# A change to a kernel

A Trainium2 kernel in Tile for eight cores. Each change is traced through the code before it is run; then its result is given, and at the end why.

## The inputs

From the reference program:

~~~python
D_MODEL = 2048
BATCH = 1
SEQ = 256
DEPTH = 1
DN_HEAD_DIM = 128
DN_HEADS = (D_MODEL // 2) // DN_HEAD_DIM
DN_WIDTH = DN_HEADS * DN_HEAD_DIM
CONV_WIDTH = 4
CHUNK = 64
POOL_WINDOWS = (2, 4, 8, 16)
POOL_GROUPS = len(POOL_WINDOWS)
POOL_WIDTH = D_MODEL - DN_WIDTH
POOL_GROUP_DIM = POOL_WIDTH // POOL_GROUPS
MIX_WIDTH = DN_WIDTH + POOL_WIDTH
IN_COLS = 4 * DN_WIDTH + 2 * DN_HEADS + POOL_WIDTH
N_EXPERTS = 16
N_GROUPS = 4
EXPERTS_PER_GROUP = N_EXPERTS // N_GROUPS
TOP_K = 2
D_EXPERT = 1024
DISPATCH_BLOCK = 128
PLE_DIM = 256
ALPHA = (2.0 * DEPTH) ** 0.25
BETA_INIT = (8.0 * DEPTH) ** -0.25
LN_EPS = 1e-5
RMS_EPS = 1e-6
kernel_name = "hybrid_deltanet_pool_groupmoe_deepnorm"
_drawn_inputs = setup_float32
def setup_float32(seed: int = 0) -> dict:
    key = jax.random.key(0)
    ks = jax.random.split(key, 24)
    f32 = jnp.float32
    nrm = lambda k, shape: jax.random.normal(k, shape, f32)
    dt = jnp.exp(jax.random.uniform(ks[5], (DEPTH, DN_HEADS), f32, math.log(1e-3), math.log(1e-1)))
    return {
        "x": nrm(ks[0], (BATCH, SEQ, D_MODEL)),
        "p": nrm(ks[1], (DEPTH, BATCH, SEQ, PLE_DIM)),
        "w_in": nrm(ks[2], (DEPTH, D_MODEL, IN_COLS)) * D_MODEL ** -0.5,
        "conv_w": nrm(ks[3], (DEPTH, CONV_WIDTH, 3 * DN_WIDTH)) * CONV_WIDTH ** -0.5,
        "a_log": jnp.log(jax.random.uniform(ks[4], (DEPTH, DN_HEADS), f32, 1.0, 16.0)),
        "dt_bias": dt + jnp.log(-jnp.expm1(-dt)),
        "dn_norm_w": 1.0 + 0.02 * nrm(ks[6], (DEPTH, DN_HEAD_DIM)),
        "pool_w": nrm(ks[7], (DEPTH, POOL_GROUPS, POOL_GROUP_DIM, POOL_GROUP_DIM)) * POOL_GROUP_DIM ** -0.5,
        "pool_scale": 1.0 + 0.1 * nrm(ks[8], (DEPTH, POOL_WIDTH)),
        "w_out": nrm(ks[9], (DEPTH, MIX_WIDTH, D_MODEL)) * (MIX_WIDTH ** -0.5 * BETA_INIT),
        "ln1_g": 1.0 + 0.02 * nrm(ks[10], (DEPTH, D_MODEL)),
        "ln1_b": 0.02 * nrm(ks[11], (DEPTH, D_MODEL)),
        "w_router": nrm(ks[12], (D_MODEL, N_EXPERTS)) * D_MODEL ** -0.5,
        "b_router": 0.01 * nrm(ks[13], (N_EXPERTS,)),
        "w_e_gate": nrm(ks[14], (DEPTH, N_EXPERTS, D_MODEL, D_EXPERT)) * D_MODEL ** -0.5,
        "w_e_up": nrm(ks[15], (DEPTH, N_EXPERTS, D_MODEL, D_EXPERT)) * D_MODEL ** -0.5,
        "w_e_down": nrm(ks[16], (DEPTH, N_EXPERTS, D_EXPERT, D_MODEL)) * (D_EXPERT ** -0.5 * BETA_INIT),
        "ln2_g": 1.0 + 0.02 * nrm(ks[17], (DEPTH, D_MODEL)),
        "ln2_b": 0.02 * nrm(ks[18], (DEPTH, D_MODEL)),
        "w_ple_proj": nrm(ks[19], (DEPTH, PLE_DIM, D_MODEL)) * (PLE_DIM ** -0.5 * BETA_INIT),
        "w_ple_gate": nrm(ks[20], (DEPTH, D_MODEL, D_MODEL)) * D_MODEL ** -0.5,
    }
def setup_float32(seed=0):
    import zlib
    import numpy as np
    out = dict(_drawn_inputs(seed))
    spreads = {}
    factors = {'dn_norm_w': 3.555, 'ln2_g': 2.948, 'ln2_b': 2.963}
    for name, (base, spread) in spreads.items():
        noise = np.random.default_rng([zlib.crc32(name.encode()), seed]).standard_normal(out[name].shape)
        drawn = base * np.exp(spread * noise) if base else spread * noise
        out[name] = __import__('jax').numpy.asarray(drawn.astype(out[name].dtype))
    for name, factor in factors.items():
        out[name] = (out[name] * factor).astype(out[name].dtype)
    return out
def setup_inputs():
    return {k: jnp.asarray(v).astype(jnp.bfloat16) for k, v in setup_float32(0).items()}
~~~

## The kernel

This version passes the check below. Parts that the changes do not touch are left out, as marked.

~~~python
import math
import ml_dtypes
import numpy as np
import concourse.bass as bass
import concourse.tile as tile
from concourse import mybir
from concourse.kernels.custom_comms.mesh import tile_mesh_allgather_device
BF = mybir.dt.bfloat16
F32 = mybir.dt.float32
F16 = mybir.dt.float16
I32 = mybir.dt.int32
ALU = mybir.AluOpType
ACT = mybir.ActivationFunctionType
AX = mybir.AxisListType
GROUP = [list(range(8))]
ALPHA = 2.0 ** 0.25
CORES = ("core_a", "core_b", "hbm")
WIN = 64
RING = 14
DEPTH = 4
DBG = None
def input_shard_spec():
# ... lines 23 to 55 left out
def kernel(tc, ins, outs):
# ... lines 57 to 61 left out
    SYNC = mybir.DependencyInfo(mybir.DependencyClass.Sync, mybir.DependencyReason.DATA)
    chain = []
    def wload(o, i):
        ins_ = nc.sync.dma_start(out=o, in_=i)
        if len(chain) >= DEPTH:
            tc.add_manual_dep(ins_.ins, chain[-DEPTH].ins.name, SYNC, reason="limit queued loads")
        chain.append(ins_)
        return ins_
    def dbg(name, ap):
        if DBG is not None:
            DBG(nc, name, ap)
    V, S, G, T = nc.vector, nc.scalar, nc.gpsimd, nc.tensor
    def allgather(o, i, pat):
        tile_mesh_allgather_device(tc, o, i, pat, replica_groups=GROUP)
    cpool_cm = tc.sbuf_pool(name="const", bufs=1)
    wpool_cm = tc.sbuf_pool(name="gu", bufs=1)
    ppool_cm = tc.psum_pool(name="psum", bufs=1)
    with cpool_cm as cp, wpool_cm as wp, ppool_cm as pp:
        def psum(name, shape=(128, 512), dt=F32):
            return pp.tile(list(shape), dt, name=name, tag="ps", bufs=4)
        def ctile(shape, dt, name, tag=None):
            return cp.tile(list(shape), dt, name=name, tag=tag or name)
        apool_cm = tc.sbuf_pool(name="pa", bufs=1)
        with apool_cm as ap_:
            def at(shape, dt, name, tag=None, bufs=1):
                return ap_.tile(list(shape), dt, name=name, tag=tag or name, bufs=bufs)
# ... lines 88 to 104 left out
            def load_head(t):
                for q in range(2):
                    wload(wq4[t][:, 8 * q:8 * q + 8], w_in[:, 8 * q:8 * q + 8, bass.ds(pid * 128 + t * 1024, 128)])
# ... lines 108 to 131 left out
            ones_f = ctile([128, 128], F32, "ones_f")
# ... lines 133 to 146 left out
            for i in range(4):
                t_ = pp.tile([128, 2, 256], F32, name=f"gu_ps{i}")
# ... lines 149 to 171 left out
            lnsl = ctile([128, 4, 256], BF, "lnsl")
# ... lines 173 to 179 left out
            def load_gu(e):
                t_ = wp.tile([128, 2, 16, 128], BF, name=f"guw{e}", tag="guw", bufs=RING)
                for k, nm in enumerate(("w_e_gate", "w_e_up")):
                    for q in range(2):
                        wload(t_[:, k, 8 * q:8 * q + 8].rearrange("p (j t) c -> p j t c", t=2),
                              ins[nm][0, e].rearrange("(j p t) c -> p j t c", j=8, t=2)[:, 4 * q:4 * q + 4])
                guw.append(t_)
            for e in range(RING):
                load_gu(e)
            def warm(n, bank=2):
                for i in range(n):
                    T.matmul(gu_ps[(bank + i) % 4 if n == 8 else bank][:].rearrange("p a b -> p (a b)"), lhsT=wz[:, 0:128], rhs=wz[:], start=True, stop=True)
# ... lines 192 to 211 left out
            PJ = [gu_ps[3][:, 0], gu_ps[0][:, 0], gu_ps[1][:, 0], gu_ps[0][:, 1]]
            PU = [gu_ps[2][:, 0], gu_ps[3][:, 1]]
            def projmm(t, c):
                mm(PJ[t], wq4[t][:, c, :], xT[:, c // 2, c % 2, :], c == 0, c == 15)
            def sigmoid(i, nm, shape=(128, 256)):
                s_ = at(list(shape), F32, nm)
                S.activation(out=s_[:], in_=i, func=ACT.Exp, scale=-1.0)
                S.activation(out=s_[:], in_=s_[:], func=ACT.Ln, bias=1.0)
                S.activation(out=s_[:], in_=s_[:], func=ACT.Exp, scale=-1.0)
                return s_
            CV = {}
            def conv(t):
                y = at([128, 256], F32, f"cv{t}")
                S.mul(out=y[:], in_=PJ[t], mul=cwT[:, 4 * t + 3:4 * t + 4])
                for d in (1, 2, 3):
                    V.scalar_tensor_tensor(out=y[:, d:256], in0=PJ[t][:, 0:256 - d], scalar=cwT[:, 4 * t + 3 - d:4 * t + 4 - d], in1=y[:, d:256], op0=ALU.mult, op1=ALU.add)
                CV[t] = (y, sigmoid(y[:], f"sg{t}"))
            def l2a(t):
                conv(t)
                y, sg = CV[t]
                V.tensor_mul(out=y[:], in0=y[:], in1=sg[:])
                sq = at([128, 256], BF, f"sq{t}")
                V.tensor_mul(out=sq[:], in0=y[:], in1=y[:])
                CV[t] = (y, sg, sq)
            def l2b(t, o):
                y, sg, sq = CV[t]
                pss = psum("pss", (128, 256))
                mm(pss[:], ones_b[:], sq[:], True, True)
                S.activation(out=sg[:], in_=pss[:], func=ACT.Ln, bias=eps6[:, 0:1])
                if t == 0:
                    S.activation(out=sg[:], in_=sg[:], func=ACT.Exp, scale=-0.5, bias=eps6[:, 1:2])
                else:
                    S.activation(out=sg[:], in_=sg[:], func=ACT.Exp, scale=-0.5)
                V.tensor_mul(out=o, in0=y[:], in1=sg[:])
# ... lines 246 to 252 left out
            zs = at([128, 256], F32, "zs")
            u = at([128, 2, 256], F16, "u")
            dT = at([128, 2, 256], F16, "dT")
            y1 = at([128, 2, 256], F16, "y1")
            evp = at([128, 8, 256], F16, "evp", tag="wq2")
            F = []
            def fill(n):
                for _ in range(min(n, len(F))):
                    F.pop(0)()
            def f_v():
                conv(2)
                V.tensor_mul(out=vT[:], in0=CV[2][0][:], in1=CV[2][1][:])
            def f_q():
                l2b(0, qT)
                V.tensor_mul(out=qd1[:], in0=qT[:, 128:256], in1=egB[:])
            def f_aq():
                paq = psum("paq", (128, 2, 128))
                for h in range(2):
                    mm(paq[:, h], kT[:, h * 128:(h + 1) * 128], qT[:, h * 128:(h + 1) * 128], True, True)
                V.tensor_mul(out=aq[:], in0=paq[:], in1=dec[:])
            def umm(h, c):
                mm(PU[h], xT[:, c // 2, c % 2, h * 128:(h + 1) * 128], wu[:, c, :], c == 0, c == 15)
                if c == 15:
                    S.copy(out=u[:, h], in_=PU[h])
            def f_tk():
                ptk = psum("ptk", (128, 4, 128), F16)
                for h in range(2):
                    T.transpose(ptk[:, h], kT[:, h * 128:(h + 1) * 128], id16[:])
                    T.transpose(ptk[:, 2 + h], vT[:, h * 128:(h + 1) * 128], id16[:])
                V.tensor_scalar(out=kdec0[:], in0=ptk[:, 0], scalar1=dec[:, 0, 127:128], scalar2=None, op0=ALU.mult)
                V.tensor_copy(out=vt[:], in_=ptk[:, 2:4])
            def f_z():
                sgz = sigmoid(PJ[3], "sgz")
                V.scalar_tensor_tensor(out=zs[:], in0=PJ[3], scalar=nwf[:, 0:1], in1=sgz[:], op0=ALU.mult, op1=ALU.mult)
            def f_pd():
                pd = psum("pd", (128, 2, 256))
                for k in range(2):
                    mm(pd[:, k, :], u[:, 0, k * 128:(k + 1) * 128], mtab[:, 0, :], True, False)
                    mm(pd[:, k, 128:256], u[:, 1, k * 128:(k + 1) * 128], mtab[:, 1, 128:256], False, True)
                S.copy(out=dT[:], in_=pd[:])
            def f_yp():
                pyp = psum("pyp", (128, 256))
                for k in range(2):
                    mm(pyp[:], pw[:, k], dT[:, k], k == 0, k == 1)
                V.tensor_scalar(out=y1[:, 1], in0=pyp[:], scalar1=nwf[:, 1:2], scalar2=None, op0=ALU.mult)
                allgather(evp[:], y1[:, 1], "R p f -> S p R f")
            def later(f, *args):
                F.append(lambda: f(*args))
            for c in range(16):
                later(projmm, 2, c)
            later(f_v)
            later(f_q)
            for c in range(16):
                later(umm, 0, c)
            later(f_aq)
            for c in range(16):
                later(umm, 1, c)
            later(f_tk)
            for c in range(8):
                later(projmm, 3, c)
            later(f_pd)
            for c in range(8, 16):
                later(projmm, 3, c)
            later(f_z)
            later(f_yp)
            pba = psum("pba", (128, 2, 16))
            for h in range(2):
                for c in range(16):
                    T.matmul(pba[:, h, :], lhsT=xT[:, c // 2, c % 2, h * 128:(h + 1) * 128], rhs=wba[:, c, :], start=(c == 0), stop=(c == 15))
            for c in range(16):
                projmm(1, c)
            ba_all = at([128, 2, 2, 8], F32, "ba_all")
            V.tensor_copy(out=ba_all[:].rearrange("p h a e -> p h (a e)"), in_=pba[:])
            ba = at([128, 2, 2], F32, "ba")
            V.tensor_copy(out=ba[:].unsqueeze(3), in_=ba_all[:, :, :, bass.ds(pid, 1)])
            beta = sigmoid(ba[:, :, 0], "beta", (128, 2))
            ya = at([128, 6, 2], F32, "ya")
            V.tensor_scalar(out=ya[:, 0], in0=ba[:, :, 1], scalar1=dtf[:, 1:2], scalar2=None, op0=ALU.add)
# ... lines 331 to 335 left out
            S.activation(out=ea[:], in_=dtf[:, 0:1], func=ACT.Exp)
            gg = at([128, 2], F32, "gg")
            V.tensor_scalar(out=gg[:], in0=ya[:, 3], scalar1=ea[:, 0:1], scalar2=-1.0, op0=ALU.mult, op1=ALU.mult)
            gbc = at([128, 2, 128], F32, "gbc")
            for h in range(2):
                V.tensor_scalar(out=gbc[:, h], in0=ones_f[:], scalar1=gg[:, h:h + 1], scalar2=None, op0=ALU.mult)
            pgam = psum("pgam", (128, 2))
            T.matmul(pgam[:], lhsT=uinclf[:], rhs=gg[:], start=True, stop=True)
            pgb = psum("pgb", (128, 2, 128))
            for h in range(2):
                T.matmul(pgb[:, h], lhsT=gbc[:, h], rhs=uinclf[:], start=True, stop=True)
            gam = at([128, 2], F32, "gam")
            V.tensor_copy(out=gam[:], in_=pgam[:])
            dec = at([128, 2, 128], F32, "dec")
            for h in range(2):
                V.scalar_tensor_tensor(out=dec[:, h], in0=pgb[:, h], scalar=gam[:, h:h + 1], in1=mneg[:], op0=ALU.subtract, op1=ALU.add)
            S.activation(out=dec[:], in_=dec[:], func=ACT.Exp)
            egB = at([128, 128], F32, "egB")
            S.activation(out=egB[:], in_=pgb[:, 1], func=ACT.Exp)
            neg1 = at([128, 1], F32, "neg1")
            S.activation(out=neg1[:], in_=gam[:, 1:2], func=ACT.Exp)
            V.tensor_scalar(out=neg1[:], in0=neg1[:], scalar1=-1.0, scalar2=None, op0=ALU.mult)
            l2a(1)
            for c in range(16):
                projmm(0, c)
            l2b(1, kT)
            l2a(0)
            pkk = psum("pkk", (128, 2, 128))
            for h in range(2):
                ks = kT[:, h * 128:(h + 1) * 128]
                T.matmul(pkk[:, h], lhsT=ks, rhs=ks, start=True, stop=True)
            fill(10)
            BT = at([128, 2, 128], BF, "BT")
            for h in range(2):
                V.scalar_tensor_tensor(out=BT[:, h], in0=pkk[:, h], scalar=beta[:, h:h + 1], in1=dec[:, h], op0=ALU.mult, op1=ALU.mult)
            def evac(h, o, i):
                if h == 0:
                    V.tensor_copy(out=o, in_=i)
                else:
                    S.copy(out=o, in_=i)
            NT, N1, LT = [], [], []
            for h in range(2):
                nt = at([128, 128], BF, f"NT{h}")
                V.tensor_mul(out=nt[:], in0=BT[:, h], in1=bd8)
                pn = psum("pn", (128, 128), BF)
                T.transpose(pn[:], nt[:], ident)
                n1 = at([128, 128], BF, f"N1{h}")
                evac(h, n1[:], pn[:])
# ... lines 384 to 387 left out
            X, XT = [None, None], [None, None]
            p2s = []
            fill(5)
            for h in range(2):
                p2 = psum("p2", (128, 2, 128))
# ... lines 393 to 396 left out
                p2s.append(n2)
            fill(4)
            for h in range(2):
                n2, n2T = p2s[h][:, 0], p2s[h][:, 1]
                p4 = psum("p4", (128, 4, 128))
                mm(p4[:, 0], n2T, n2, True, True)
                mm(p4[:, 1], n2, n2T, True, True)
                mm(p4[:, 2], ident, ident, True, False)
                mm(p4[:, 2], ident, N1[h][:], False, False)
                mm(p4[:, 2], ident, n2, False, False)
                mm(p4[:, 2], NT[h][:], n2, False, True)
                mm(p4[:, 3], ident, ident, True, False)
                mm(p4[:, 3], ident, NT[h][:], False, False)
                mm(p4[:, 3], ident, n2T, False, False)
                mm(p4[:, 3], n2, NT[h][:], False, True)
                n4 = at([128, 4, 128], BF, f"N4{h}")
                evac(h, n4[:], p4[:])
                p2s[h] = n4
            fill(3)
            for h in range(2):
                n4, n4T, P, PT = (p2s[h][:, k] for k in range(4))
                p8 = psum("p8", (128, 2, 128))
                mm(p8[:, 0], ident, P, True, False)
                mm(p8[:, 0], PT, n4, False, True)
                mm(p8[:, 1], ident, PT, True, False)
                mm(p8[:, 1], n4, PT, False, True)
                xx = at([128, 2, 128], BF, f"X{h}", bufs=2)
                evac(h, xx[:], p8[:])
                X[h] = xx
            for l in range(4):
                fill(5)
                ys = []
                for h in range(2):
                    py = psum("py", (128, 128))
                    mm(py[:], LT[h][:, l], X[h][:, 0], True, True)
                    y = at([128, 128], BF, f"Y{h}", bufs=2)
                    evac(h, y[:], py[:])
                    ys.append(y)
                fill(5)
                for h in range(2):
                    px = psum("px", (128, 2, 128))
                    if l < 3:
                        mm(px[:, 0], ident, X[h][:, 0], True, False)
                        mm(px[:, 0], X[h][:, 1], ys[h][:], False, True)
                    mm(px[:, 1], ident, X[h][:, 1], True, False)
                    mm(px[:, 1], ys[h][:], X[h][:, 1], False, True)
                    xx = at([128, 2, 128], BF, f"X{h}", bufs=2) if l < 3 else at([128, 2, 128], F16, f"XF{h}")
                    if l < 3:
                        evac(h, xx[:], px[:])
                    else:
                        evac(h, xx[:, 1], px[:, 1])
                    X[h] = xx
            fill(100)
            pu = psum("pu", (128, 128))
            mm(pu[:], X[0][:, 1], vt[:, 0], True, True)
            vn0 = at([128, 128], F16, "vn0")
            V.tensor_scalar(out=vn0[:], in0=pu[:], scalar1=beta[:, 0:1], scalar2=None, op0=ALU.mult)
            pS = psum("pS", (128, 128))
            mm(pS[:], kdec0[:], vn0[:], True, True)
            S1 = at([128, 128], F16, "S1")
            V.tensor_copy(out=S1[:], in_=pS[:])
            pks = psum("pks", (128, 128))
            mm(pks[:], kT[:, 128:256], S1[:], True, True)
            po = psum("po", (128, 256))
            mm(po[:, 0:128], vn0[:], aq[:, 0], True, True)
            R1 = at([128, 128], F16, "R1")
            V.scalar_tensor_tensor(out=R1[:], in0=pks[:], scalar=neg1[:, 0:1], in1=vt[:, 1], op0=ALU.mult, op1=ALU.add)
            pu1 = psum("pu1", (128, 128))
            mm(pu1[:], X[1][:, 1], R1[:], True, True)
            vn1 = at([128, 128], F16, "vn1")
            V.tensor_scalar(out=vn1[:], in0=pu1[:], scalar1=beta[:, 1:2], scalar2=None, op0=ALU.mult)
            mm(po[:, 128:256], S1[:], qd1[:], True, False)
            mm(po[:, 128:256], vn1[:], aq[:, 1], False, True)
            osq = at([128, 256], BF, "osq")
            S.activation(out=osq[:], in_=po[:], func=ACT.Square)
            pos_ = psum("pos_", (128, 256))
            mm(pos_[:], ones_b[:], osq[:], True, True)
            ro = at([128, 256], F32, "ro")
            S.activation(out=ro[:], in_=pos_[:], func=ACT.Ln, scale=1.0 / 128, bias=eps6[:, 0:1])
            S.activation(out=ro[:], in_=ro[:], func=ACT.Exp, scale=-0.5)
            V.tensor_mul(out=ro[:], in0=ro[:], in1=zs[:])
            V.tensor_mul(out=y1[:, 0], in0=po[:], in1=ro[:])
            dbg("y1", y1[:])
            evd = at([128, 8, 256], F16, "evd", tag="wq3")
            allgather(evd[:], y1[:, 0], "R p f -> S p R f")
            prt = at([128, 16, 16], F32, "prt")
            g1f = at([128, 2, 16], F32, "g1f")
            V.tensor_copy(out=g1f[:], in_=ln1p[:])
            s16 = at([128, 2, 16], F32, "s16")
            for k in range(2):
                V.tensor_mul(out=prt[:], in0=wr[:], in1=g1f[:, k].unsqueeze(2).to_broadcast([128, 16, 16]))
                V.tensor_reduce(out=s16[:, k], in_=prt[:].rearrange("p j e -> p e j"), axis=AX.X, op=ALU.add)
            pgw = psum("pgw", (128, 2, 16))
            mm(pgw[:], ones_f[:], s16[:], True, True)
            gwm = at([128, 16], F32, "gwm")
            V.tensor_scalar(out=gwm[:], in0=pgw[:, 0], scalar1=1.0 / 2048, scalar2=None, op0=ALU.mult)
            c16 = ctile([128, 16], F32, "c16")
            V.tensor_tensor(out=c16[:], in0=pgw[:, 1], in1=brb[:], op=ALU.add)
            g1sf = at([128, 2], F32, "g1sf")
            V.tensor_copy(out=g1sf[:], in_=g1s[:])
            wc = at([128, 2, 17], F32, "wc")
            V.memset(wc[:], 1.0)
            for k in range(2):
                V.scalar_tensor_tensor(out=wc[:, k, 0:16], in0=wrs[:, k], scalar=g1sf[:, k:k + 1], in1=gwm[:], op0=ALU.mult, op1=ALU.subtract)
            r32 = ctile([128, 2, 256], F32, "r32")
            e2i = ctile([128, 2, 18], F32, "e2i")
            sT = at([128, 2, 256], BF, "sT")
            e2r = ctile([128, 2, 256], BF, "e2r")
            rT = at([128, 2, 256], F32, "rT")
            pmT, pm = gu_ps[1], gu_ps[2]
            def mixT(w, ev, k):
                for R in range(8):
                    T.matmul(pmT[:, k], lhsT=wos[w][:, R, k * 128:(k + 1) * 128], rhs=ev[:, R, :], start=w == 1 and R == 0 and k == 0, stop=w == 0 and R == 7, skip_group_check=True)
            def mix(w, ev, h):
                for R in range(8):
                    T.matmul(pm[:, h], lhsT=ev[:, R, h * 128:(h + 1) * 128], rhs=wos[w][:, R, :], start=w == 1 and R == 0 and h == 0, stop=w == 0 and R == 7, skip_group_check=True)
            for k in range(2):
                mixT(1, evp, k)
            for h in range(2):
                mix(1, evp, h)
            warm(4, 3)
            for k in range(2):
                mixT(0, evd, k)
            for k in range(2):
                V.scalar_tensor_tensor(out=rT[:, k].rearrange("p (a n) -> p a n", a=1), in0=xT[:, bass.ds(pid, 1), k, :], scalar=ALPHA, in1=pmT[:, k].rearrange("p (a n) -> p a n", a=1), op0=ALU.mult, op1=ALU.add)
                S.activation(out=sT[:, k], in_=rT[:, k], func=ACT.Square)
            mix(0, evd, 0)
# ... lines 524 to 527 left out
            for h in range(2):
                for k in range(2):
                    mm(pl[:, h, 0:17], rT[:, k, h * 128:(h + 1) * 128], wc[:, k], k == 0, k == 1)
            mix(0, evd, 1)
            e2done = V.tensor_copy(out=e2i[:], in_=pl[:])
            with tc.issue_after(e2done.ins):
                for h in range(2):
                    V.scalar_tensor_tensor(out=r32[:, h], in0=xs_[:, h], scalar=ALPHA, in1=pm[:, h], op0=ALU.mult, op1=ALU.add)
                V.tensor_copy(out=e2r[:], in_=r32[:])
            dbg("r32", r32[:])
            plg = psum("plg", (128, 2, 2, 8), BF)
            for k in range(2):
                for t in range(2):
                    T.transpose(plg[:, k, t, :], lnrows[:, k, t::2], ident[0:8, 0:8])
            gb1 = ctile([128, 2, 2, 8], F32, "gb1")
            V.tensor_copy(out=gb1[:], in_=plg[:])
            pl2 = psum("pl2", (128, 2, 2, 8), BF)
            for m in range(2):
                for k in range(2):
                    T.transpose(pl2[:, m, k, :], lnrows[:, 2 + m, k * 128:(k + 1) * 128], ident[0:8, 0:8])
            gb2 = ctile([128, 2, 8, 2], BF, "gb2")
            V.tensor_copy(out=gb2[:].rearrange("p k r m -> p m k r"), in_=pl2[:])
            g2f = ctile([128, 2], F32, "g2f")
            V.tensor_copy(out=g2f[:], in_=g2s[:])
            ppT = psum("ppT", (128, 2, 2, 128), BF)
            for h in range(2):
                for k in range(2):
                    T.transpose(ppT[:, k, h], pb_[:, h, k * 128:(k + 1) * 128], ident)
            pT = at([128, 2, 256], BF, "pT")
            S.copy(out=pT[:], in_=ppT[:].rearrange("p k h n -> p k (h n)"))
            hp = ctile([128, 2, 256], F32, "hp")
            for h in range(2):
                ppp = psum("ppp", (128, 256))
                for k in range(2):
                    mm(ppp[:], pT[:, k, h * 128:(h + 1) * 128], wpp[:, k], k == 0, k == 1)
                S.mul(out=hp[:, h], in_=ppp[:], mul=0.5)
            hpb = ctile([128, 2, 256], F32, "hpb")
            for h in range(2):
                V.tensor_tensor(out=hpb[:, h], in0=hp[:, h], in1=lnsl[:, 3], op=ALU.add)
            io = ctile([128, 512], F16, "io")
            G.iota(io[:], [[1, 512]], base=0, channel_multiplier=0, allow_small_or_imprecise_dtypes=True)
            tm = ctile([128, 2, 16], F32, "tm")
            ta = ctile([128, 2, 16], F32, "ta")
            ti = ctile([128, 32], F32, "ti")
            G.iota(ti[:], [[0, 2], [1, 16]], base=0, channel_multiplier=0, allow_small_or_imprecise_dtypes=True)
            tiv = ti[:].rearrange("p (h e) -> p h e", h=2)
            V.tensor_scalar(out=tm[:], in0=tiv, scalar1=-(2.0 ** -21), scalar2=1.0, op0=ALU.mult, op1=ALU.add)
            V.tensor_scalar(out=ta[:], in0=tiv, scalar1=-1e-30, scalar2=16e-30, op0=ALU.mult, op1=ALU.add)
            pat = ctile([128, 32], F32, "pat")
            V.tensor_scalar(out=pat[:], in0=ti[:], scalar1=0.5, scalar2=None, op0=ALU.is_gt)
            warm(7, 3)
        bpool_cm = tc.sbuf_pool(name="pb", bufs=1, reuse_waits="tile")
        dpool_cm = tc.sbuf_pool(name="pdn", bufs=1, reuse_waits="tile")
        with dpool_cm as dp:
          hall = dp.tile([128, 9, 512], BF, name="hall")
          G.memset(hall[:, 8, :], 0.0)
          hidT = dp.tile([128, 768], BF, name="hidT")
          CwT = dp.tile([128, 4, 256], BF, name="CwT")
          ax1 = dp.tile([128, 2, 256], F32, name="ax1")
          axT = dp.tile([128, 2, 256], F32, name="axT")
          with bpool_cm as bp:
            def bt(shape, dt, name):
                return bp.tile(list(shape), dt, name=name)
            evf = ctile([128, 8, 2, 18], F32, "evf")
            allgather(evf[:].rearrange("p r h f -> p r (h f)"), e2i[:].rearrange("p h f -> p (h f)"), "R p f -> S p R f")
            evb = ctile([128, 8, 2, 256], BF, "evb", "x8")
            allgather(evb[:].rearrange("p r h f -> p r (h f)"), e2r[:].rearrange("p h f -> p (h f)"), "R p f -> S p R f")
            sm = bt([128, 2, 18], F32, "sm")
            V.tensor_reduce(out=sm[:], in_=evf[:].rearrange("p r h f -> p h f r"), axis=AX.X, op=ALU.add)
            mu = bt([128, 2], F32, "mu")
            var = bt([128, 2], F32, "var")
# ... lines 599 to 601 left out
            V.tensor_mul(out=var[:], in0=mu[:], in1=mu[:])
            V.scalar_tensor_tensor(out=var[:], in0=sm[:, :, 17], scalar=1.0 / 2048, in1=var[:], op0=ALU.mult, op1=ALU.subtract)
            V.tensor_scalar(out=var[:], in0=var[:], scalar1=0.0, scalar2=None, op0=ALU.max)
            S.activation(out=var[:], in_=var[:], func=ACT.Ln, bias=eps6[:, 2:3])
# ... lines 606 to 608 left out
            for h in range(2):
                V.scalar_tensor_tensor(out=lg[:, h], in0=sm[:, h, 0:16], scalar=rstd[:, h:h + 1], in1=c16[:], op0=ALU.mult, op1=ALU.add)
            dbg("lg", lg[:])
            mx = bt([128, 2], F32, "mx")
            V.tensor_reduce(out=mx[:], in_=lg[:], axis=AX.X, op=ALU.max)
            V.tensor_tensor(out=lg[:], in0=lg[:], in1=mx[:].unsqueeze(2).to_broadcast([128, 2, 16]), op=ALU.subtract)
            ex = bt([128, 2, 16], F32, "ex")
            S.activation(out=ex[:], in_=lg[:], func=ACT.Exp)
# ... lines 617 to 621 left out
            kf = key[:].rearrange("p h g e -> p h (g e)")
            V.tensor_mul(out=kf, in0=ex[:], in1=tm[:])
            V.tensor_tensor(out=kf, in0=kf, in1=ta[:], op=ALU.add)
            m1 = bt([128, 2, 4], F32, "m1")
            m2 = bt([128, 2, 4], F32, "m2")
            k1 = bt([128, 2, 4, 4], F32, "k1")
            k2 = bt([128, 2, 4, 4], F32, "k2")
            key2 = bt([128, 2, 4, 4], F32, "key2")
            b44 = lambda a: a.unsqueeze(3).to_broadcast([128, 2, 4, 4])
            V.tensor_reduce(out=m1[:], in_=key[:], axis=AX.X, op=ALU.max)
            V.tensor_tensor(out=k1[:], in0=key[:], in1=b44(m1[:]), op=ALU.is_equal)
            V.scalar_tensor_tensor(out=key2[:], in0=k1[:], scalar=-4.0, in1=key[:], op0=ALU.mult, op1=ALU.add)
# ... lines 634 to 670 left out
            P = bt([128, 2, 512], BF, "P")
# ... lines 672 to 694 left out
            gsem = tc.alloc_semaphore("gsem")
            xes = {}
            def window(e):
                xe = bp.tile([128, 2, 16, WIN], BF, name="xe", bufs=2)
                for q in range(2):
                    xes["last"] = V.tensor_copy(out=xe[:, q], in_=xg[:, bass.ds(st_v[e + q], 8192)].rearrange("p (c n) -> p c n", n=512)[:, :, 0:WIN])
                xes[e] = xe
            window(0)
            firstx = xes["last"]
            for e in range(0, 16, 2):
# ... lines 705 to 713 left out
                        def over(c, first, lastc):
                            for q in range(2):
                                for k in range(2):
                                    if c is None:
                                        l_, r_ = wz[:, 0:128], wz[:, 0:256 - WIN]
                                    else:
                                        l_ = guw[e + q][:, k].rearrange("p c n -> p (c n)")[:, bass.ds(c * 128, 128)]
                                        r_ = xg[:, bass.ds(st_pe[e + q] + c * 512 + WIN, 256 - WIN)]
                                    mm(gus[q][:, k, WIN:256], l_, r_, first, lastc)
# ... lines 723 to 761 left out
                for q in range(2):
                    h1 = bp.tile([128, 256], F32, name="h1", bufs=2)
# ... lines 764 to 766 left out
          with epool_cm as ep:
            def et(shape, dt, name):
                return ep.tile(list(shape), dt, name=name)
            wds = []
            for e in range(0, 16, 2):
                t_ = wp.tile([128, 2, 8, 256], BF, name=f"wd{e}", tag="guw", bufs=RING)
# ... lines 773 to 777 left out
            YT = et([128, 2, 768], BF, "YT")
            dsem = tc.alloc_semaphore("dsem")
            wg = wp.tile([128, 8, 2, 256], BF, name="wg", tag="guw", bufs=RING)
# ... lines 781 to 786 left out
            for e in range(0, 16, 2):
                he = ep.tile([128, 2, 8, WIN], BF, name=f"he{e}")
# ... lines 789 to 797 left out
                        def over2(c, first, lastc):
                            for q in range(2):
                                for k in range(2):
                                    if c is None:
                                        l_, r_ = wz[:, 0:128], wz[:, 0:256 - WIN]
                                    else:
                                        l_ = wdt[:, q].rearrange("p r c -> p (r c)")[:, bass.ds(c * 256 + k * 128, 128)]
                                        r_ = hf[:, bass.ds(st_pe[e + q] + c * 512 + WIN, 256 - WIN)]
                                    mm(yps[q][:, k, WIN:256], l_, r_, first, lastc)
# ... lines 807 to 819 left out
            for q in range(4):
                for k in range(2):
                    T.transpose(py_[:, q, k], YT[:, k, q * 128:(q + 1) * 128], ident)
            Y = et([128, 4, 256], BF, "Y")
            V.tensor_copy(out=Y[:, 0:2], in_=py_[:, 0:2].rearrange("p q k c -> p q (k c)"))
            S.copy(out=Y[:, 2:4], in_=py_[:, 2:4].rearrange("p q k c -> p q (k c)"))
            r2 = et([128, 2, 256], F32, "r2")
            jk2 = et([128, 256], F32, "jk2")
            ev4 = []
            for h in range(2):
                hs = slice(h * 128, (h + 1) * 128)
# ... lines 831 to 841 left out
                for k in range(2):
                    V.scalar_tensor_tensor(out=e4b[:, k * 128:(k + 1) * 128], in0=prt2[:, k], scalar=g2f[:, k:k + 1], in1=axT[:, k, hs], op0=ALU.mult, op1=ALU.add)
                ev = et([128, 8, 130], F32, f"ev4{h}")
                allgather(ev[:], e4i[:], "R p f -> S p R f")
                ev4.append(ev)
            dbg("r2", r2[:])
            mh = et([128, 2], F32, "mh")
# ... lines 849 to 854 left out
            for R in range(8):
                for k in range(2):
                    mm(pgw2[:], gb2[:, k, R, :], wg[:, R, k, :], R == 0 and k == 0, R == 7 and k == 1)
            gw = et([2, 256], F32, "gw")
            S.copy(out=gw[:], in_=pgw2[:])
            for h in range(2):
                sm2 = et([128, 2], F32, f"sm2{h}")
                V.tensor_reduce(out=sm2[:], in_=ev4[h][:, :, 128:130].rearrange("p r f -> p f r"), axis=AX.X, op=ALU.add)
                ms = et([128, 2], F32, f"ms{h}")
                va2 = et([128, 1], F32, f"va2{h}")
                rs2 = et([128, 2], F32, f"rs2{h}")
                V.tensor_scalar(out=ms[:, 0:1], in0=sm2[:, 0:1], scalar1=-1.0 / 2048, scalar2=None, op0=ALU.mult)
                V.tensor_mul(out=va2[:], in0=ms[:, 0:1], in1=ms[:, 0:1])
                V.scalar_tensor_tensor(out=va2[:], in0=sm2[:, 1:2], scalar=1.0 / 2048, in1=va2[:], op0=ALU.mult, op1=ALU.subtract)
                V.tensor_scalar(out=va2[:], in0=va2[:], scalar1=0.0, scalar2=1e-5, op0=ALU.max, op1=ALU.add)
                G.tensor_tensor(out=rs2[:, 0:1], in0=va2[:], in1=mh[:, 0:1], op=ALU.pow)
                V.tensor_mul(out=ms[:, 1:2], in0=va2[:], in1=rs2[:, 0:1])
                V.tensor_scalar(out=rs2[:, 1:2], in0=rs2[:, 0:1], scalar1=0.5, scalar2=None, op0=ALU.mult)
                pms = psum("pms", (2, 128))
                T.transpose(pms[:], ms[:], identf[:])
                msT = et([2, 128], F32, f"msT{h}")
                V.tensor_copy(out=msT[:], in_=pms[:])
                pg = psum("pg", (128, 256))
                for R in range(8):
                    for k in range(2):
                        mm(pg[:], ev4[h][:, R, k * 64:(k + 1) * 64].bitcast(BF), wg[:, R, k, :], R == 0 and k == 0, False)
                mm(pg[:], msT[:], gw[:], False, True)
                if h == 0:
                    warm(4)
                S.activation(out=lo[:, h], in_=pg[:], func=ACT.Tanh, scale=rs2[:, 1:2])
                V.tensor_scalar(out=x2[:, h], in0=r2[:, h], scalar1=ms[:, 0:1], scalar2=rs2[:, 0:1], op0=ALU.add, op1=ALU.mult)
                V.tensor_tensor(out=x2[:, h], in0=x2[:, h], in1=lnsl[:, 2], op=ALU.mult)
                V.tensor_tensor(out=x2[:, h], in0=x2[:, h], in1=hpb[:, h], op=ALU.add)
                V.tensor_mul(out=lo[:, h], in0=lo[:, h], in1=hp[:, h])
                e5i = et([128, 256], BF, f"e5i{h}")
                V.tensor_tensor(out=e5i[:], in0=lo[:, h], in1=x2[:, h], op=ALU.add)
# ... lines 891 to 895 left out
~~~

## The check

Each version is built for the chip and then run in the instruction-level simulator with its race detector on. The run must end, and the outputs must be finite and agree with the reference within bounds. A version can fail by a data race, a semaphore race, a deadlock, NaN or inf, wrong values, a read of memory that it has not written, or a refusal by the build. The simulator fills memory that was never written with NaN and refuses most reads of bytes that still belong to an earlier tile. Tile gives a tile its slot at its first write; tiles of one tag take their slots in the order in which the code first writes them, while other ready work may be reordered; a deadlock over slots is found when the kernel is built.

## Change 1, to the kernel above

~~~diff
--- before.py
+++ after.py
@@ -305,22 +305,23 @@
             for c in range(16):
                 later(umm, 0, c)
             later(f_aq)
+            later(f_tk)
             for c in range(16):
                 later(umm, 1, c)
-            later(f_tk)
-            for c in range(8):
+            later(f_pd)
+            for c in range(4):
                 later(projmm, 3, c)
-            later(f_pd)
-            for c in range(8, 16):
+            later(f_yp)
+            for c in range(4, 16):
                 later(projmm, 3, c)
             later(f_z)
-            later(f_yp)
             pba = psum("pba", (128, 2, 16))
             for h in range(2):
                 for c in range(16):
                     T.matmul(pba[:, h, :], lhsT=xT[:, c // 2, c % 2, h * 128:(h + 1) * 128], rhs=wba[:, c, :], start=(c == 0), stop=(c == 15))
             for c in range(16):
                 projmm(1, c)
+            l2a(1)
             ba_all = at([128, 2, 2, 8], F32, "ba_all")
             V.tensor_copy(out=ba_all[:].rearrange("p h a e -> p h (a e)"), in_=pba[:])
             ba = at([128, 2, 2], F32, "ba")
@@ -339,6 +340,8 @@
             gbc = at([128, 2, 128], F32, "gbc")
             for h in range(2):
                 V.tensor_scalar(out=gbc[:, h], in0=ones_f[:], scalar1=gg[:, h:h + 1], scalar2=None, op0=ALU.mult)
+            for c in range(16):
+                projmm(0, c)
             pgam = psum("pgam", (128, 2))
             T.matmul(pgam[:], lhsT=uinclf[:], rhs=gg[:], start=True, stop=True)
             pgb = psum("pgb", (128, 2, 128))
@@ -355,16 +358,13 @@
             neg1 = at([128, 1], F32, "neg1")
             S.activation(out=neg1[:], in_=gam[:, 1:2], func=ACT.Exp)
             V.tensor_scalar(out=neg1[:], in0=neg1[:], scalar1=-1.0, scalar2=None, op0=ALU.mult)
-            l2a(1)
-            for c in range(16):
-                projmm(0, c)
             l2b(1, kT)
             l2a(0)
             pkk = psum("pkk", (128, 2, 128))
             for h in range(2):
                 ks = kT[:, h * 128:(h + 1) * 128]
                 T.matmul(pkk[:, h], lhsT=ks, rhs=ks, start=True, stop=True)
-            fill(10)
+            fill(6)
             BT = at([128, 2, 128], BF, "BT")
             for h in range(2):
                 V.scalar_tensor_tensor(out=BT[:, h], in0=pkk[:, h], scalar=beta[:, h:h + 1], in1=dec[:, h], op0=ALU.mult, op1=ALU.mult)
@@ -424,7 +424,7 @@
                 evac(h, xx[:], p8[:])
                 X[h] = xx
             for l in range(4):
-                fill(5)
+                fill(4)
                 ys = []
                 for h in range(2):
                     py = psum("py", (128, 128))
@@ -432,7 +432,7 @@
                     y = at([128, 128], BF, f"Y{h}", bufs=2)
                     evac(h, y[:], py[:])
                     ys.append(y)
-                fill(5)
+                fill(4)
                 for h in range(2):
                     px = psum("px", (128, 2, 128))
                     if l < 3:
@@ -446,23 +446,26 @@
                     else:
                         evac(h, xx[:, 1], px[:, 1])
                     X[h] = xx
-            fill(100)
             pu = psum("pu", (128, 128))
             mm(pu[:], X[0][:, 1], vt[:, 0], True, True)
+            fill(4)
             vn0 = at([128, 128], F16, "vn0")
             V.tensor_scalar(out=vn0[:], in0=pu[:], scalar1=beta[:, 0:1], scalar2=None, op0=ALU.mult)
             pS = psum("pS", (128, 128))
             mm(pS[:], kdec0[:], vn0[:], True, True)
+            fill(4)
             S1 = at([128, 128], F16, "S1")
             V.tensor_copy(out=S1[:], in_=pS[:])
             pks = psum("pks", (128, 128))
             mm(pks[:], kT[:, 128:256], S1[:], True, True)
             po = psum("po", (128, 256))
             mm(po[:, 0:128], vn0[:], aq[:, 0], True, True)
+            fill(4)
             R1 = at([128, 128], F16, "R1")
             V.scalar_tensor_tensor(out=R1[:], in0=pks[:], scalar=neg1[:, 0:1], in1=vt[:, 1], op0=ALU.mult, op1=ALU.add)
             pu1 = psum("pu1", (128, 128))
             mm(pu1[:], X[1][:, 1], R1[:], True, True)
+            fill(100)
             vn1 = at([128, 128], F16, "vn1")
             V.tensor_scalar(out=vn1[:], in0=pu1[:], scalar1=beta[:, 1:2], scalar2=None, op0=ALU.mult)
             mm(po[:, 128:256], S1[:], qd1[:], True, False)
@@ -475,29 +478,10 @@
             S.activation(out=ro[:], in_=pos_[:], func=ACT.Ln, scale=1.0 / 128, bias=eps6[:, 0:1])
             S.activation(out=ro[:], in_=ro[:], func=ACT.Exp, scale=-0.5)
             V.tensor_mul(out=ro[:], in0=ro[:], in1=zs[:])
-            V.tensor_mul(out=y1[:, 0], in0=po[:], in1=ro[:])
+            y1done = V.tensor_mul(out=y1[:, 0], in0=po[:], in1=ro[:])
             dbg("y1", y1[:])
             evd = at([128, 8, 256], F16, "evd", tag="wq3")
             allgather(evd[:], y1[:, 0], "R p f -> S p R f")
-            prt = at([128, 16, 16], F32, "prt")
-            g1f = at([128, 2, 16], F32, "g1f")
-            V.tensor_copy(out=g1f[:], in_=ln1p[:])
-            s16 = at([128, 2, 16], F32, "s16")
-            for k in range(2):
-                V.tensor_mul(out=prt[:], in0=wr[:], in1=g1f[:, k].unsqueeze(2).to_broadcast([128, 16, 16]))
-                V.tensor_reduce(out=s16[:, k], in_=prt[:].rearrange("p j e -> p e j"), axis=AX.X, op=ALU.add)
-            pgw = psum("pgw", (128, 2, 16))
-            mm(pgw[:], ones_f[:], s16[:], True, True)
-            gwm = at([128, 16], F32, "gwm")
-            V.tensor_scalar(out=gwm[:], in0=pgw[:, 0], scalar1=1.0 / 2048, scalar2=None, op0=ALU.mult)
-            c16 = ctile([128, 16], F32, "c16")
-            V.tensor_tensor(out=c16[:], in0=pgw[:, 1], in1=brb[:], op=ALU.add)
-            g1sf = at([128, 2], F32, "g1sf")
-            V.tensor_copy(out=g1sf[:], in_=g1s[:])
-            wc = at([128, 2, 17], F32, "wc")
-            V.memset(wc[:], 1.0)
-            for k in range(2):
-                V.scalar_tensor_tensor(out=wc[:, k, 0:16], in0=wrs[:, k], scalar=g1sf[:, k:k + 1], in1=gwm[:], op0=ALU.mult, op1=ALU.subtract)
             r32 = ctile([128, 2, 256], F32, "r32")
             e2i = ctile([128, 2, 18], F32, "e2i")
             sT = at([128, 2, 256], BF, "sT")
@@ -514,6 +498,26 @@
                 mixT(1, evp, k)
             for h in range(2):
                 mix(1, evp, h)
+            with tc.issue_after(y1done.ins):
+                prt = at([128, 16, 16], F32, "prt")
+                g1f = at([128, 2, 16], F32, "g1f")
+                V.tensor_copy(out=g1f[:], in_=ln1p[:])
+                s16 = at([128, 2, 16], F32, "s16")
+                for k in range(2):
+                    V.tensor_mul(out=prt[:], in0=wr[:], in1=g1f[:, k].unsqueeze(2).to_broadcast([128, 16, 16]))
+                    V.tensor_reduce(out=s16[:, k], in_=prt[:].rearrange("p j e -> p e j"), axis=AX.X, op=ALU.add)
+                pgw = psum("pgw", (128, 2, 16))
+                mm(pgw[:], ones_f[:], s16[:], True, True)
+                gwm = at([128, 16], F32, "gwm")
+                V.tensor_scalar(out=gwm[:], in0=pgw[:, 0], scalar1=1.0 / 2048, scalar2=None, op0=ALU.mult)
+                c16 = ctile([128, 16], F32, "c16")
+                V.tensor_tensor(out=c16[:], in0=pgw[:, 1], in1=brb[:], op=ALU.add)
+                g1sf = at([128, 2], F32, "g1sf")
+                V.tensor_copy(out=g1sf[:], in_=g1s[:])
+                wc = at([128, 2, 17], F32, "wc")
+                V.memset(wc[:], 1.0)
+                for k in range(2):
+                    V.scalar_tensor_tensor(out=wc[:, k, 0:16], in0=wrs[:, k], scalar=g1sf[:, k:k + 1], in1=gwm[:], op0=ALU.mult, op1=ALU.subtract)
             warm(4, 3)
             for k in range(2):
                 mixT(0, evd, k)
@@ -535,46 +539,47 @@
                     V.scalar_tensor_tensor(out=r32[:, h], in0=xs_[:, h], scalar=ALPHA, in1=pm[:, h], op0=ALU.mult, op1=ALU.add)
                 V.tensor_copy(out=e2r[:], in_=r32[:])
             dbg("r32", r32[:])
-            plg = psum("plg", (128, 2, 2, 8), BF)
-            for k in range(2):
-                for t in range(2):
-                    T.transpose(plg[:, k, t, :], lnrows[:, k, t::2], ident[0:8, 0:8])
-            gb1 = ctile([128, 2, 2, 8], F32, "gb1")
-            V.tensor_copy(out=gb1[:], in_=plg[:])
-            pl2 = psum("pl2", (128, 2, 2, 8), BF)
-            for m in range(2):
-                for k in range(2):
-                    T.transpose(pl2[:, m, k, :], lnrows[:, 2 + m, k * 128:(k + 1) * 128], ident[0:8, 0:8])
-            gb2 = ctile([128, 2, 8, 2], BF, "gb2")
-            V.tensor_copy(out=gb2[:].rearrange("p k r m -> p m k r"), in_=pl2[:])
-            g2f = ctile([128, 2], F32, "g2f")
-            V.tensor_copy(out=g2f[:], in_=g2s[:])
-            ppT = psum("ppT", (128, 2, 2, 128), BF)
-            for h in range(2):
-                for k in range(2):
-                    T.transpose(ppT[:, k, h], pb_[:, h, k * 128:(k + 1) * 128], ident)
-            pT = at([128, 2, 256], BF, "pT")
-            S.copy(out=pT[:], in_=ppT[:].rearrange("p k h n -> p k (h n)"))
-            hp = ctile([128, 2, 256], F32, "hp")
-            for h in range(2):
-                ppp = psum("ppp", (128, 256))
-                for k in range(2):
-                    mm(ppp[:], pT[:, k, h * 128:(h + 1) * 128], wpp[:, k], k == 0, k == 1)
-                S.mul(out=hp[:, h], in_=ppp[:], mul=0.5)
-            hpb = ctile([128, 2, 256], F32, "hpb")
-            for h in range(2):
-                V.tensor_tensor(out=hpb[:, h], in0=hp[:, h], in1=lnsl[:, 3], op=ALU.add)
-            io = ctile([128, 512], F16, "io")
-            G.iota(io[:], [[1, 512]], base=0, channel_multiplier=0, allow_small_or_imprecise_dtypes=True)
-            tm = ctile([128, 2, 16], F32, "tm")
-            ta = ctile([128, 2, 16], F32, "ta")
-            ti = ctile([128, 32], F32, "ti")
-            G.iota(ti[:], [[0, 2], [1, 16]], base=0, channel_multiplier=0, allow_small_or_imprecise_dtypes=True)
-            tiv = ti[:].rearrange("p (h e) -> p h e", h=2)
-            V.tensor_scalar(out=tm[:], in0=tiv, scalar1=-(2.0 ** -21), scalar2=1.0, op0=ALU.mult, op1=ALU.add)
-            V.tensor_scalar(out=ta[:], in0=tiv, scalar1=-1e-30, scalar2=16e-30, op0=ALU.mult, op1=ALU.add)
-            pat = ctile([128, 32], F32, "pat")
-            V.tensor_scalar(out=pat[:], in0=ti[:], scalar1=0.5, scalar2=None, op0=ALU.is_gt)
+            with tc.issue_after(e2done.ins):
+                plg = psum("plg", (128, 2, 2, 8), BF)
+                for k in range(2):
+                    for t in range(2):
+                        T.transpose(plg[:, k, t, :], lnrows[:, k, t::2], ident[0:8, 0:8])
+                gb1 = ctile([128, 2, 2, 8], F32, "gb1")
+                V.tensor_copy(out=gb1[:], in_=plg[:])
+                pl2 = psum("pl2", (128, 2, 2, 8), BF)
+                for m in range(2):
+                    for k in range(2):
+                        T.transpose(pl2[:, m, k, :], lnrows[:, 2 + m, k * 128:(k + 1) * 128], ident[0:8, 0:8])
+                gb2 = ctile([128, 2, 8, 2], BF, "gb2")
+                V.tensor_copy(out=gb2[:].rearrange("p k r m -> p m k r"), in_=pl2[:])
+                g2f = ctile([128, 2], F32, "g2f")
+                V.tensor_copy(out=g2f[:], in_=g2s[:])
+                ppT = psum("ppT", (128, 2, 2, 128), BF)
+                for h in range(2):
+                    for k in range(2):
+                        T.transpose(ppT[:, k, h], pb_[:, h, k * 128:(k + 1) * 128], ident)
+                pT = at([128, 2, 256], BF, "pT")
+                S.copy(out=pT[:], in_=ppT[:].rearrange("p k h n -> p k (h n)"))
+                hp = ctile([128, 2, 256], F32, "hp")
+                for h in range(2):
+                    ppp = psum("ppp", (128, 256))
+                    for k in range(2):
+                        mm(ppp[:], pT[:, k, h * 128:(h + 1) * 128], wpp[:, k], k == 0, k == 1)
+                    S.mul(out=hp[:, h], in_=ppp[:], mul=0.5)
+                hpb = ctile([128, 2, 256], F32, "hpb")
+                for h in range(2):
+                    V.tensor_tensor(out=hpb[:, h], in0=hp[:, h], in1=lnsl[:, 3], op=ALU.add)
+                io = ctile([128, 512], F16, "io")
+                G.iota(io[:], [[1, 512]], base=0, channel_multiplier=0, allow_small_or_imprecise_dtypes=True)
+                tm = ctile([128, 2, 16], F32, "tm")
+                ta = ctile([128, 2, 16], F32, "ta")
+                ti = ctile([128, 32], F32, "ti")
+                G.iota(ti[:], [[0, 2], [1, 16]], base=0, channel_multiplier=0, allow_small_or_imprecise_dtypes=True)
+                tiv = ti[:].rearrange("p (h e) -> p h e", h=2)
+                V.tensor_scalar(out=tm[:], in0=tiv, scalar1=-(2.0 ** -21), scalar2=1.0, op0=ALU.mult, op1=ALU.add)
+                V.tensor_scalar(out=ta[:], in0=tiv, scalar1=-1e-30, scalar2=16e-30, op0=ALU.mult, op1=ALU.add)
+                pat = ctile([128, 32], F32, "pat")
+                V.tensor_scalar(out=pat[:], in0=ti[:], scalar1=0.5, scalar2=None, op0=ALU.is_gt)
             warm(7, 3)
         bpool_cm = tc.sbuf_pool(name="pb", bufs=1, reuse_waits="tile")
         dpool_cm = tc.sbuf_pool(name="pdn", bufs=1, reuse_waits="tile")
@@ -870,17 +875,15 @@
                 G.tensor_tensor(out=rs2[:, 0:1], in0=va2[:], in1=mh[:, 0:1], op=ALU.pow)
                 V.tensor_mul(out=ms[:, 1:2], in0=va2[:], in1=rs2[:, 0:1])
                 V.tensor_scalar(out=rs2[:, 1:2], in0=rs2[:, 0:1], scalar1=0.5, scalar2=None, op0=ALU.mult)
+                pg = psum("pg", (128, 256))
+                for R in range(8):
+                    for k in range(2):
+                        mm(pg[:], ev4[h][:, R, k * 64:(k + 1) * 64].bitcast(BF), wg[:, R, k, :], R == 0 and k == 0, False)
                 pms = psum("pms", (2, 128))
                 T.transpose(pms[:], ms[:], identf[:])
                 msT = et([2, 128], F32, f"msT{h}")
                 V.tensor_copy(out=msT[:], in_=pms[:])
-                pg = psum("pg", (128, 256))
-                for R in range(8):
-                    for k in range(2):
-                        mm(pg[:], ev4[h][:, R, k * 64:(k + 1) * 64].bitcast(BF), wg[:, R, k, :], R == 0 and k == 0, False)
                 mm(pg[:], msT[:], gw[:], False, True)
-                if h == 0:
-                    warm(4)
                 S.activation(out=lo[:, h], in_=pg[:], func=ACT.Tanh, scale=rs2[:, 1:2])
                 V.tensor_scalar(out=x2[:, h], in0=r2[:, h], scalar1=ms[:, 0:1], scalar2=rs2[:, 0:1], op0=ALU.add, op1=ALU.mult)
                 V.tensor_tensor(out=x2[:, h], in0=x2[:, h], in1=lnsl[:, 2], op=ALU.mult)
~~~

### Trace

1. The hunks, in order.
 - F queue: `f_tk` moves in front of `umm(1, c)`; `f_pd` moves ahead of all `projmm(3, c)`; `f_yp` moves after four of them; `f_z` is last. Tag "ps", banks `gu_ps[0]` and `gu_ps[3]`, tile `evp` (tag "wq2").
 - `l2a(1)` moves up before `ba_all`; `projmm(0, c)` moves up before `pgam` (bank `gu_ps[3]`).
 - `fill(10)` becomes 6; the loop fills become 4; `fill(100)` is split into 4, 4, 4, 100 in the recurrence tail.
 - `y1done` is named; the `prt`..`wc` block moves after `mix(1, evp, h)`, under `tc.issue_after(y1done.ins)`.
 - The `plg`..`pat` block goes under `tc.issue_after(e2done.ins)`.
 - End: the 16 `pg` products move ahead of `pms`, and `warm(4)` goes.

2. Queue count. The new list holds 16 projmm2 (0..15), `f_v` 16, `f_q` 17, umm0 18..33, `f_aq` 34, `f_tk` 35, umm1 36..51, `f_pd` 52, projmm3 53..56, `f_yp` 57, projmm3 58..69, `f_z` 70. That is 71, as before. Fills 6+5+4+3 = 18 pop indices 0..17. Eight fills of 4 pop 18..49. The tail pops 50..53, 54..57, 58..61, then the rest.

3. Does any consumer precede its filler? `pu` reads `vt[:, 0]`: `f_tk` is index 35, popped in the first fill of l = 2 (34..37). `pS` reads `kdec0`, written in that same call. `po` reads `aq` from `f_aq`, index 34. `qd1` comes from `f_q`, index 17, in `fill(3)`. `zs` comes from `f_z`, popped by `fill(100)` before `V.tensor_mul(out=ro[:], in0=ro[:], in1=zs[:])`. Every read is traced after its writer.

4. Do the fillers' own inputs exist? `f_v` (16) follows projmm2 c = 15. `f_q` needs `CV[0]` from `l2a(0)` and `egB`, both before `fill(6)`. `f_tk` needs `vT` (16), `kT` and `dec`, all earlier. `f_pd` (52) needs both halves of `u`; umm1 c = 15 is 51 and does `S.copy(out=u[:, h], in_=PU[h])`. `f_yp` (57) needs `dT` from 52. `f_z` (70) follows projmm3 c = 15 (69). The Python names `dec` and `egB` are bound before the first pop. `vt`, `kdec0`, `aq` and `qd1` have their allocations in left-out lines, which the diff does not alter.

5. `l2a(1)` moved up. It reads `PJ[1]` after its 16 products, `cwT`, and writes `cv1`, `sg1`, `sq1`. Nothing on the printed lines between the old and new places writes those. The line that fills `cwT` is left out; its use does not rest on `ba`, `gg` or `dec`. It allocates no "ps" tile, so `pba` waiting beside it costs no slot.

6. `projmm(0, c)` moved up. `PJ[0] = gu_ps[3][:, 0]`; c = 0 starts, c = 15 stops, with no other group traced in that bank between. The bank's next user is umm1 on `PU[1] = gu_ps[3][:, 1]`, from index 36, long after `conv(0)`. The start there clears written bits over the bank, as the Trainium skill's PSUM page states, but not data, and `PJ[0]` has no further accumulation. `PJ[3]` shares bank 0 with `PJ[1]` likewise: index 53 against a group finished before the queue began.

7. Could splitting an accumulation across fills break it? projmm3 c = 0 falls in the first tail fill, c = 1..3 in the second, c = 4..7 in the third, and the rest in the last. Between them run `pd`, `pS`, `pyp`, `pks`, `po`, `pu1`, all in "ps" slots, which are other banks than `gu_ps`. No start lands in bank 0 meanwhile. umm1 c = 12, 13 come in the last loop fill and 14, 15 in the tail, with no other start in bank 3. The sums stay whole.

8. "ps" slots, four. In the tail: `pu` live, `pd` second; `vn0` frees `pu`; `pS` with `pyp`; then `S1` frees `pS`; `pks` and `po`; `R1` frees `pks`; `pu1` with `po`; then `pos_`. In traced order at most two or three are live. In l = 2, `paq` and `ptk` open and close inside their calls. Each evacuation depends only on work traced earlier, and `po`, which waits for `pu1` and `pos_` queued behind it, leaves slots for them.

9. `evp` earlier. It takes the "wq2" slot; the last reader of `wq4[2]` is projmm2 c = 15, index 15, against 57. `evd` takes "wq3"; its last reader is index 69, before the `evd` gather. That follows from the tag only if `wq4[2]` and `wq4[3]` carry those tags; their allocation is in left-out lines. `y1[:, 1]` is read by the first gather while `y1[:, 0]` is written later: disjoint columns. Both gathers keep their relative order.

10. First `issue_after`. Its Vector instructions are `g1f`, `prt`, `s16`, `gwm`, `c16`, `g1sf`, `wc`. Is any of them an ancestor of `y1done`? `y1done` reads `po` and `ro`; none feeds those. Consumers: `wc` is read by the `pl` products, `c16` by `lg`, both later. `pgw` gets its slot after `pos_`, its inputs are `ones_f` and `s16`, and `gwm` and `c16` evacuate it. On TensorE, `pgw` stands after the `mix(1, ...)` products, which wait for `evp`; that gather needs `y1[:, 1]` only, so no circle arises. `V.tensor_mul` is used for its return as `V.tensor_copy` is in `e2done`.

11. Second `issue_after`. The Vector copies out of `plg` and `pl2` now wait behind `e2done`, which reads `pl`. Could `plg`, `pl2`, `ppT`, `ppp` fill the four slots and starve `pl`? `pl` is first written before them in code, and one tag's tiles are first written in code order, so `pl` holds a slot already. `pl`'s products need `rT`, `sT`, `wc` and `ones_b`, none of them in the block. `ppT` and `ppp` drain on ScalarE, free of the edge. The GpSimd iotas are not tied either. The names `gb2`, `hp`, `hpb`, `tm`, `ta`, `pat` stay bound for later readers.

12. `pg` before `pms`. `pg` starts at R = 0, k = 0; its last product `mm(pg[:], msT[:], gw[:], False, True)` follows a transpose into `pms`. Does that transpose clear `pg`'s bits? Two live PSUM tiles never share a bank, so the clear stays in the `pms` bank. `msT` waits on `pms`, and the last product on `msT`, all forward. Two tiles live per h, four for both: they fit even if h = 1 runs ahead.

13. `warm(4)` removed. It wrote only `gu_ps[2]` from `wz`; nothing printed after it reads that bank as data, and no wait of another instruction rested on it.

14. Weighing. No ordering is dropped: every moved read follows its writer, and all waits are Tile's own. The riskiest new access is the earlier `evp` gather into the slot of `wq4[2]`; the sixteen projmm2 entries at indices 0..15, ahead of `f_yp` at 57, close it. Next is the Vector edge holding `plg` behind `e2done`, closed by `pl` being written first. The forecast is a pass, with the residual doubt in the builder's slot scheduling and the left-out allocations.

Verdict before the run: it passes the check (chance of passing: 86 in 100).

### Result

The version passed the check.

## Why change 1 passed

A near version read memory that it had not written, or went out of bounds:

~~~text
concourse.bass_interp.WorkerFailure: Worker process crashed during simulation: 1 (exit code 1), 2 (exit code 1), 3 (exit code 1), 4 (exit code 1), 5 (exit code 1), 6 (exit code 1), 7 (exit code 1), 8 (exit code 1)
Worker 1 raised RuntimeError: Attempt to read data for sbuf tensor vt_354 (id: 65) accessed memory that's uninitialized
(The other workers' errors are in this exception's `raised`, and on stderr.)
~~~

From that version to this one:

~~~diff
--- before.py
+++ after.py
@@ -306,7 +306,7 @@
                 later(umm, 0, c)
             later(f_aq)
+            later(f_tk)
             for c in range(16):
                 later(umm, 1, c)
-            later(f_tk)
             later(f_pd)
             for c in range(4):
~~~

The place where the change could most easily have broken is the read of `vt` in `mm(pu[:], X[0][:, 1], vt[:, 0], True, True)`. Only `f_tk` writes it, with `V.tensor_copy(out=vt[:], in_=ptk[:, 2:4])`, and `f_tk` is code that runs only when `fill` pops it. The change removes the `fill(100)` that stood before `pu` and cuts the fills. Before `pu` the pops are 6+5+4+3 = 18, plus eight fills of 4, so 50 entries, indices 0 to 49.

In this version `later(f_tk)` follows `later(f_aq)`: sixteen `projmm`, `f_v`, `f_q`, sixteen `umm`, `f_aq`, then `f_tk` at index 35, popped in the first fill of `l` = 2. The copy is traced before the read.

In the near version `f_tk` followed all sixteen `umm(1, c)`, at index 51, so it was popped by the `fill(4)` after `pu`. The read was traced with no earlier write, and the message names that tile: `vt_354` "accessed memory that's uninitialized". The kernel before the change also had `f_tk` at index 51, but its fills popped 62 entries and `fill(100)` drained the rest before `pu`.

The rule comes from the code and the message: here Tile orders a reader only behind a writer already traced.

On a chip. No chip run of this version is shown, and a pass in the simulator leaves that open.

The trace in hindsight. Steps 2 and 3 decided it: 50 pops before `pu` and `f_tk` at index 35. The recount agrees.

Step 7 is false in "Between them run `pd`": `f_pd` is index 52, ahead of `projmm(3, 0)` at 53, so `pd` lies between no pieces of that sum; and the last loop fill, indices 46 to 49, takes `umm(1, c)` for c = 10 to 13, not only 12 and 13. Its conclusion stands.

Step 14 calls the `evp` gather the riskiest access; the near run shows it was the `vt` read, which step 3 had closed. That gather, which steps 9 and 14 call earlier, is earlier only in the queue, index 57 against 70: `fill(100)` used to pop it before `pu`, and now it is popped after the product into `pS`.

Steps 3 and 4 (allocation of `vt` and others), 5 (`cwT`), 9 (tags of `wq4`) and 11 (the pool and tag of `pl`) leaned on left-out lines. The result settles the doubt about slots and the two `issue_after` blocks.

To carry over. When deferred work is popped from a queue in counted fills and a final drain moves past a consumer, recount the pops before each consumer against the queue index of the entry that writes its operand.
